# A change to a kernel

A Trainium2 kernel in Tile for eight cores. Each change is traced through the code before it is run; then its result is given, and at the end why.

## The inputs

From the reference program:

~~~python
D_MODEL = 1024
BATCH = 1
SEQ = 512
DEPTH = 2
H_ATTN = 8
D_ATTN = 64
ATTN_QK = H_ATTN * 2 * D_ATTN
ATTN_V = H_ATTN * 2 * D_ATTN
Q_BLOCK = 128
N_BUCKETS = 32
MAX_DISTANCE = 128
H_MLSTM = 4
DK_MLSTM = 128
DV_MLSTM = 256
MLSTM_QK = H_MLSTM * DK_MLSTM
MLSTM_V = H_MLSTM * DV_MLSTM
N_MLSTM_GATES = 4
CONV_WIDTH = 3
MLSTM_CHUNK = 64
D_FF = ((8 * D_MODEL // 3 + 255) // 256) * 256
EPS = 1e-6
SPLIT_SIZES = (ATTN_QK, ATTN_QK, ATTN_V, MLSTM_QK, MLSTM_QK, MLSTM_V, MLSTM_V,
               N_MLSTM_GATES * H_MLSTM, D_MODEL, D_MODEL)
D_IN = 2 * ATTN_QK + ATTN_V + 2 * MLSTM_QK + 2 * MLSTM_V + N_MLSTM_GATES * H_MLSTM + 2 * D_MODEL
kernel_name = 'hybrid_diffattn_mlstm_encoder'
_drawn_inputs = setup_float32
def setup_float32(seed: int = 0) -> dict:
    key = jax.random.key(0)
    ks = jax.random.split(key, 24)
    nrm = jax.random.normal
    D = D_MODEL
    def gain(k, n):
        return 1.0 + 0.05 * nrm(k, (DEPTH, n), jnp.float32)
    ib = 0.1 * nrm(ks[13], (DEPTH, 2, H_MLSTM), jnp.float32)
    fb = jnp.linspace(3.0, 6.0, H_MLSTM, dtype=jnp.float32) + 0.1 * nrm(ks[14], (DEPTH, 2, H_MLSTM), jnp.float32)
    return {
        'x': nrm(ks[0], (BATCH, SEQ, D), jnp.float32),
        'rel_bias': 0.5 * nrm(ks[1], (N_BUCKETS, H_ATTN), jnp.float32),
        'ln_mix_pre': gain(ks[2], D),
        'ln_mix_post': gain(ks[3], D),
        'ln_ffn_pre': gain(ks[4], D),
        'ln_ffn_post': gain(ks[5], D),
        'w_in': nrm(ks[6], (DEPTH, D, D_IN), jnp.float32) * D ** -0.5,
        'lambda_q1': 0.1 * nrm(ks[7], (DEPTH, D_ATTN), jnp.float32),
        'lambda_k1': 0.1 * nrm(ks[8], (DEPTH, D_ATTN), jnp.float32),
        'lambda_q2': 0.1 * nrm(ks[9], (DEPTH, D_ATTN), jnp.float32),
        'lambda_k2': 0.1 * nrm(ks[10], (DEPTH, D_ATTN), jnp.float32),
        'attn_subln': gain(ks[11], 2 * D_ATTN),
        'mlstm_conv': nrm(ks[12], (DEPTH, CONV_WIDTH, 2 * MLSTM_QK), jnp.float32) * CONV_WIDTH ** -0.5,
        'mlstm_gate_bias': jnp.concatenate([ib, fb], axis=1),
        'mlstm_norm': gain(ks[15], MLSTM_V),
        'w_branch_attn': nrm(ks[16], (DEPTH, ATTN_V, D), jnp.float32) * ATTN_V ** -0.5,
        'w_branch_mlstm': nrm(ks[17], (DEPTH, MLSTM_V, D), jnp.float32) * MLSTM_V ** -0.5,
        'w_out': nrm(ks[18], (DEPTH, D, D), jnp.float32) * D ** -0.5,
        'w_gate_up': nrm(ks[19], (DEPTH, D, 2 * D_FF), jnp.float32) * D ** -0.5,
        'w_down': nrm(ks[20], (DEPTH, D_FF, D), jnp.float32) * D_FF ** -0.5,
    }
def setup_float32(seed=0):
    import zlib
    import numpy as np
    out = dict(_drawn_inputs(seed))
    spreads = {}
    factors = {'lambda_q2': 3.392}
    for name, (base, spread) in spreads.items():
        noise = np.random.default_rng([zlib.crc32(name.encode()), seed]).standard_normal(out[name].shape)
        drawn = base * np.exp(spread * noise) if base else spread * noise
        out[name] = __import__('jax').numpy.asarray(drawn.astype(out[name].dtype))
    for name, factor in factors.items():
        out[name] = (out[name] * factor).astype(out[name].dtype)
    return out
def setup_inputs():
    return {k: jnp.asarray(v).astype(jnp.bfloat16) for k, v in setup_float32(0).items()}
~~~

## The kernel

This version passes the check below. Parts that the changes do not touch are left out, as marked.

~~~python
import math
from contextlib import nullcontext
import numpy as np
import ml_dtypes
import concourse.bass as bass
from concourse import mybir
BF = mybir.dt.bfloat16
F32 = mybir.dt.float32
I32 = mybir.dt.int32
ALU = mybir.AluOpType
ACT = mybir.ActivationFunctionType
CORES = ("core_a", "core_b", "hbm")
GROUPS = [list(range(8))]
DEPTH = 2
NH = 2
HT = 256
TOK = 32
EPS = 1e-6
def input_shard_spec():
    return {
        "rel_bias": (None, CORES),
        "w_branch_attn": (None, None, CORES),
        "w_branch_mlstm": (None, None, CORES),
        "w_out": (None, CORES, None),
        "w_down": (None, CORES, None),
        "mlstm_norm": (None, CORES),
        "mlstm_gate_bias": (None, None, ("core_a", "core_b")),
    }
def _bucket_onehot():
    rel = np.arange(1024) - 511
    n = np.abs(rel)
    thr = np.array([1, 2, 3, 4, 5, 6, 7, 8, 12, 16, 23, 32, 46, 64, 91])
    b = np.searchsorted(thr, n, side="right") + np.where(rel > 0, 16, 0)
    oh = np.zeros((32, 1024), np.float32)
    oh[b, np.arange(1024)] = 8.0
    return oh
def kernel(tc, ins, outs):
# ... lines 38 to 58 left out
    brow_d = nc.dram_tensor("brow_scratch", [1, 1024], BF)
    ET = mybir.EngineType
# ... lines 61 to 69 left out
    ):
        xr = ap_.tile([64, 1024], BF, name="xr")
        for hf in range(NH):
            nc.sync.dma_start(out=xr[hf * 32 : hf * 32 + 32, :], in_=ins["x"][0, bass.ds(pid_s * TOK + hf * HT, TOK), :])
        LN = ("ln_mix_pre", "ln_mix_post", "ln_ffn_pre", "ln_ffn_post")
        vec0_r = cp.tile([16, 128], BF, name="vec0_r")
        vecs_r = cp.tile([64, 128], BF, name="vecs_r")
        cbf = cp.tile([128, 4, 128], BF, name="cbf")
        nc.scalar.dma_start(out=cbf[:], in_=c_bf[:, :, :])
        nc.scalar.dma_start(out=vec0_r[:], in_=ins[LN[0]][:, :].rearrange("l (k p) -> (l k) p", p=128))
        IDB = cbf[:, 0, :]
        JB = cbf[:, 1, :]
        maskt = cbf[:, 2:4, :]
        def win(l, c0, idx=None):
            idx = pid_s if idx is None else idx
            return ins["w_in"][l, :, bass.ds(idx * 128 + c0, 128)].rearrange("(k p) c -> p k c", p=128)
        def alloc_in(l):
            w = {}
            for nm in ("aq", "ak", "mq", "mk"):
                w[nm] = wp.tile([128, 8, 128], BF, name=f"w_{nm}{l}", tag=f"w_{nm}")
            w["tok"] = wp.tile([128, 8, 388], BF, name=f"w_tok{l}", tag="w_tok")
            w["g16"] = wp.tile([128, 8, 16], BF, name=f"w_g16{l}", tag="w_g16")
            return w
        def load_tok(l, w):
            q = nc.sync
            q.dma_start(out=w["g16"][:], in_=ins["w_in"][l, :, 6144:6160].rearrange("(k p) c -> p k c", p=128))
            q.dma_start(out=w["tok"][:, :, 0:128], in_=win(l, 2048))
            q.dma_start(out=w["tok"][:, :, 128:256], in_=win(l, 4096))
            q.dma_start(out=w["tok"][:, :, 256:384], in_=win(l, 5120))
        def fix_gates(w):
            nc.vector.tensor_copy(
                w["tok"][:, :, 384:388].unsqueeze(3),
                w["g16"][:].rearrange("p k (g h) -> p k g h", h=4)[:, :, :, bass.ds(hd_v, 1)],
            )
        def load_qk(l, w, names):
            src = {"aq": win(l, 0), "ak": win(l, 1024), "mq": win(l, 3072, hd), "mk": win(l, 3584, hd)}
            for nm in names:
                nc.sync.dma_start(out=w[nm][:], in_=src[nm])
        def alloc_mix(l, w):
            for nm in ("ga", "gm", "bra", "brm"):
                w[nm] = wp.tile([128, 8, 128], BF, name=f"w_{nm}{l}", tag=f"w_{nm}")
            w["out"] = wp.tile([128, 1024], BF, name=f"w_out{l}", tag="w_out")
        def load_mix(l, w, names):
            src = {
                "ga": win(l, 6160), "gm": win(l, 7184),
                "bra": ins["w_branch_attn"][l].rearrange("(k p) c -> p k c", p=128),
                "brm": ins["w_branch_mlstm"][l].rearrange("(k p) c -> p k c", p=128),
                "out": ins["w_out"][l],
            }
            for nm in names:
                nc.sync.dma_start(out=w[nm][:], in_=src[nm])
        def alloc_ffn(l, w):
            w["gu"] = wp.tile([128, 8, 704], BF, name=f"w_gu{l}", tag="w_gu")
            w["dn"] = wp.tile([128, 3, 1024], BF, name=f"w_dn{l}", tag="w_dn")
        def load_ffn(l, w):
            q = nc.sync
            q.dma_start(out=w["gu"][:, :, 0:352], in_=ins["w_gate_up"][l, :, bass.ds(pid_s * 352, 352)].rearrange("(k p) c -> p k c", p=128))
            q.dma_start(out=w["gu"][:, :, 352:704], in_=ins["w_gate_up"][l, :, bass.ds(pid_s * 352 + 2816, 352)].rearrange("(k p) c -> p k c", p=128))
            q.dma_start(out=w["dn"][:, 0:2, :], in_=ins["w_down"][l, 0:256, :].rearrange("(k p) c -> p k c", p=128))
            q.dma_start(out=w["dn"][0:96, 2, :], in_=ins["w_down"][l, 256:352, :])
        def holds(w, names, src):
            for nm in names:
                if nm == "out":
                    spots = [w[nm][0:1, 0:1]]
                else:
                    at = {"tok": (0, 128, 256), "gu": (0, 352)}.get(nm, (0,))
                    spots = [w[nm][0:1, 0, c : c + 1] for c in at]
                    if nm == "dn":
                        spots.append(w[nm][0:1, 2, 0:1])
                for spot in spots:
                    nc.gpsimd.tensor_copy(spot, src)
        W = [alloc_in(0), alloc_in(1) if False else None]
        load_tok(0, W[0])
        for n_, nm in enumerate(LN[1:]):
            nc.scalar.dma_start(out=vecs_r[n_ * 16 : n_ * 16 + 16, :], in_=ins[nm][:, :].rearrange("l (k p) -> (l k) p", p=128))
# ... lines 145 to 149 left out
        gbr = cp.tile([1, DEPTH * 4], BF, name="gbr")
        nc.scalar.dma_start(out=gbr[:], in_=ins["mlstm_gate_bias"][:, :, :].rearrange("l g o -> o (l g)"))
        rb = cp.tile([32, 1], BF, name="rb")
        nc.scalar.dma_start(out=rb[:], in_=ins["rel_bias"][:, :])
        onehot = cp.tile([32, 1024], BF, name="onehot")
        nc.scalar.dma_start(out=onehot[:], in_=c_oh[:, :])
        cf = cp.tile([128, 4, 128], F32, name="cf")
        ident = cf[:, 0, :]
        ones_f = cf[:, 3, :]
        lamr = cp.tile([1, 4, DEPTH * 64], BF, name="lamr")
        for n_, nm in enumerate(("lambda_q1", "lambda_k1", "lambda_q2", "lambda_k2")):
            nc.scalar.dma_start(out=lamr[:, n_, :], in_=ins[nm][:, :].rearrange("(o l) d -> o (l d)", o=1))
        ones_b = cp.tile([128, 128], BF, name="ones_b")
        nc.vector.memset(ones_b[:], 1.0)
        mean_b = cp.tile([128, 128], BF, name="mean_b")
        nc.vector.memset(mean_b[:], 1.0 / 1024)
        one = cp.tile([128, 1], F32, name="one")
        nc.vector.memset(one[:], 1.0)
        onesr = cp.tile([1, 128], F32, name="onesr")
        nc.vector.memset(onesr[:], 1.0)
        epsr = cp.tile([1, TOK], F32, name="epsr")
        nc.vector.memset(epsr[:], EPS)
        xT = [ap_.tile([128, 8, TOK], F32, name=f"xT{hf}") for hf in range(NH)]
        vec0 = cp.tile([128, 16], F32, name="vec0")
        vecs = cp.tile([128, 64], F32, name="vecs")
        def gvec(nm, l):
            n_ = LN.index(nm)
            return vec0[:, l * 8 : l * 8 + 8] if n_ == 0 else vecs[:, (2 * n_ - 2 + l) * 8 : (2 * n_ - 2 + l) * 8 + 8]
        def rsqrt_of(dst, m, n, tag):
            P = dst.shape[0]
            y = wk.tile([P, n], F32, name=f"rs_y{tag}")
            t = wk.tile([P, n], F32, name=f"rs_t{tag}")
            nc.vector.tensor_scalar(y[:].bitcast(I32), m.bitcast(I32), -0.5, float(0x5F370000), op0=ALU.mult, op1=ALU.add)
            nc.vector.scalar_tensor_tensor(t[:], y[:], 0.6155076480504195, y[:], op0=ALU.mult, op1=ALU.mult)
            nc.vector.tensor_tensor(t[:], t[:], m, op=ALU.mult)
            nc.vector.scalar_tensor_tensor(t[:], t[:], -2.0450783982827136, t[:], op0=ALU.add, op1=ALU.mult)
            nc.vector.scalar_tensor_tensor(dst, t[:], 1.8799081414701022, y[:], op0=ALU.add, op1=ALU.mult)
        def rsqrt(dst, src, scale, n, tag):
            m = wk.tile([dst.shape[0], n], F32, name=f"rs_m{tag}")
            nc.vector.tensor_scalar(m[:], src, scale, EPS, op0=ALU.mult, op1=ALU.add)
            rsqrt_of(dst, m[:], n, tag)
        def bc_t(ap2):
            return ap2.unsqueeze(2).to_broadcast([128, 8, TOK])
        def bc_k(ap2):
            return ap2.unsqueeze(1).to_broadcast([128, 8, TOK])
        def normed(src3, g, dst, hook=None):
            sq = wk.tile([128, 8, TOK], BF, name="nsq")
            nc.vector.tensor_tensor(sq[:], src3, src3, op=ALU.mult)
            ps = pav.tile([128, TOK], F32, name="av")
# ... lines 199 to 201 left out
            t = wk.tile([128, 8, TOK], F32, name="pn")
# ... lines 203 to 205 left out
            r = wk.tile([128, TOK], F32, name="nr")
            rsqrt_of(r[:], ps[:], TOK, "n")
            nc.vector.tensor_tensor(dst, t[:], bc_k(r[:]), op=ALU.mult)
        def post_norm(yT, hf, g, padded=None):
            t = wk.tile([128, 8, TOK], F32, name="pn2")
            normed(yT[:], g, t[:])
            if padded is None:
                nc.vector.tensor_tensor(xT[hf][:], xT[hf][:], t[:], op=ALU.add)
            else:
                z = padded[:]
                dst = bass.AP(tensor=z.tensor, offset=z.offset, ap=[list(z.ap[0]), [257, 4], [128, 2], [4, TOK]])
                x4, t4 = (v[:].rearrange("p (q c) t -> p q c t", c=2) for v in (xT[hf], t))
                nc.vector.tensor_tensor(dst, x4, t4, op=ALU.add)
        def pre_norm(hf, g, hook=None):
            ho = wk.tile([128, TOK, 8], BF, name="hown")
            normed(xT[hf][:], g, ho[:].rearrange("p t k -> p k t"), hook)
            return ho
        def gather_start(*pairs, stream=None):
            with tc.collective(replica_groups=GROUPS, shared_outs=[d for d, _ in pairs], sems=len(pairs), stream=stream) as cc:
                waits = []
                for (d, x), recv in zip(pairs, cc.sems):
                    inc = cc.remote_dma_broadcast_einops(d, x, remote_sem=recv, repeat="R p f -> S p R f")
                    waits.append((cc, recv, inc, d))
            def wait():
                for cc, recv, inc, d in waits:
                    cc.wait_inc(recv, inc, acquire=[d])
            return wait
        class Exchange:
            def __init__(self, outs_, stream):
                self.block = tc.collective(replica_groups=GROUPS, shared_outs=outs_, sems=len(outs_), stream=stream)
                self.cc = self.block.__enter__()
                self.sems = iter(self.cc.sems)
            def gather(self, dst, src):
                recv = next(self.sems)
                inc = self.cc.remote_dma_broadcast_einops(dst, src, remote_sem=recv, repeat="R p f -> S p R f")
                return lambda: self.cc.wait_inc(recv, inc, acquire=[dst])
            def gather_h(self, t, ho):
                return self.gather(t[:].rearrange("p r t k -> p r (t k)"), ho[:].rearrange("p t k -> p (t k)"))
            def close(self):
                self.block.__exit__(None, None, None)
        def rs_start(hf):
            dst, src = yT[hf][:], part[hf][:]
            with tc.collective(
                replica_groups=GROUPS, shared_outs=[dst], shared_ins=[src], sems=1, stream=f"rs{hf}"
            ) as cc:
                (recv,) = cc.sems
                inc = cc.remote_dma_broadcast_einops(
                    dst, src.rearrange("p m (s t) -> p m s t", s=8), remote_sem=recv,
                    reduce="R p m S t -> S p m t", op=ALU.add,
                )
            return lambda: cc.wait_inc(recv, inc, acquire=[dst], acquire_for_writing=[src])
        def flat2(t):
            return t[:].rearrange("p r t k -> p r (t k)")
        def gather_h(t, ho):
            return gather_start((flat2(t), ho[:].rearrange("p t k -> p (t k)")))
        def h_tile(name, hf):
            return ap_.tile([128, 8, TOK, 8], BF, name=f"{name}{hf}", tag=f"{name}{hf}")
        def warm(n, pool=pav, name="av"):
            ps = pool.tile([128, 512], F32, name=name)
            for _ in range(n):
                nc.tensor.matmul(ps[:], IDB, tbias[:, 0:512], start=True, stop=True)
        def flat(t):
            return t[:].rearrange("p r t k -> p (r t) k")
        alloc_mix(0, W[0])
        alloc_ffn(0, W[0])
        with tc.manual_schedule(**ordered):
            v0ps = psc.tile([128, 16], BF, name="s")
            xtp = psc.tile([128, 8, 64], BF, name="s")
# ... lines 274 to 280 left out
            start = Exchange([t[:].rearrange("p r t k -> p r (t k)") for t in cur], None)
            wait0 = start.gather_h(cur[0], ho)
            nc.vector.tensor_copy(xT[1][:], xtp[:, :, 32:64])
            ho = pre_norm(1, gvec("ln_mix_pre", 0))
            wait1 = start.gather_h(cur[1], ho)
            start.close()
            wait0()
# ... lines 288 to 295 left out
            vps = psc.tile([128, 64], BF, name="s")
# ... lines 297 to 299 left out
        for hf in range(NH):
            t = cp.tile([128, 8, 128], BF, name=f"xz{hf}")
            nc.gpsimd.memset(t[:], 0.0)
            xz.append(t)
        zi = cp.tile([128, 4, 33], F32, name="zi")
        nc.vector.memset(zi[:], 0.0)
        ex = cp.tile([128, 2, 4], F32, name="ex")
        nc.vector.memset(ex[:], 0.0)
        M = cp.tile([33, 512], BF, name="M")
        nc.vector.memset(M[:], 0.0)
        vM = cp.tile([128, 4, 129], BF, name="vM")
        nc.vector.memset(vM[:, :, 128:129], 1.0)
        raws = []
        for nm in ("mqp", "mkp"):
            t = cp.tile([128, 514], BF, name=nm)
# ... lines 315 to 317 left out
        def inproj(l):
            w = W[l]
            a = dict(
                qT=ap_.tile([128, 512], BF, name="qT"), kT=ap_.tile([128, 512], BF, name="kT"),
                vA=ap_.tile([128, 4, 128], BF, name="vA"), sgo=ap_.tile([128, 4, 132], F32, name="sgo"),
                G=ap_.tile([128, 4, 4], F32, name="G"),
                tga=ap_.tile([128, 512], BF, name="tga"), tgm=ap_.tile([128, 512], BF, name="tgm"),
            )
            def copy(on_act, dst, src):
                if on_act:
                    nc.scalar.activation(dst, src, ACT.Copy)
                else:
                    nc.vector.tensor_copy(dst, src)
            def proj_steps(nm, hf, ps):
                def step(k):
                    return lambda: nc.tensor.matmul(
                        ps, w[nm][:, k, :], flat(cur[hf])[:, :, k], start=(k == 0), stop=(k == 7)
                    )
                return [step(k) for k in range(8)]
            def projT(nm, hf):
                ps = pp.tile([128, HT], F32, name="pp")[:]
                for step in proj_steps(nm, hf, ps):
                    step()
                return ps
            def tok_steps(b, ps):
                hf, b2 = divmod(b, 2)
                def step(k):
                    def go():
                        lhs = flat(cur[hf])[:, b2 * 128 : b2 * 128 + 128, k]
                        nc.tensor.matmul(ps, lhs, w["tok"][:, k, 0 : ps.shape[1]], start=(k == 0), stop=(k == 7))
                        if k == 0 and hf == 0:
                            nc.tensor.matmul(
                                ps[:, 384:388], ones_b[0:1, :], gbr[:, 4 * l : 4 * l + 4], start=False, stop=False,
                                skip_group_check=True,
                            )
                    return go
                return [step(k) for k in range(8)]
            def tok_evac(b, ps, on_act):
                if b < 2:
                    copy(True, a["G"][:, b, :], ps[:, 384:388])
                nc.scalar.activation(a["sgo"][:, b, 0 : ps.shape[1] - 256], ps[:, 256:], ACT.Tanh, scale=0.5)
                copy(on_act, vM[:, b, 0:128], ps[:, 128:256])
                copy(on_act, a["vA"][:, b, :], ps[:, 0:128])
            def tok(b):
                ps = pp.tile([128, 388], F32, name="pp")[:]
                for step in tok_steps(b, ps):
                    step()
                tok_evac(b, ps, True)
            def raw(n_, hf):
                copy(True, raws[n_][:, 1 + hf * HT : 1 + (hf + 1) * HT], projT(("mq", "mk")[n_], hf))
            def qk_evac(nm, hf, ps, on_act):
                copy(on_act, a["qT" if nm == "aq" else "kT"][:, hf * HT : (hf + 1) * HT], ps)
            def aq(hf):
                qk_evac("aq", hf, projT("aq", hf), True)
            def ak(hf):
                qk_evac("ak", hf, projT("ak", hf), True)
            def gates0():
                ps = pav.tile([128, 2, 4], F32, name="av")
                for b2 in range(2):
                    for k in range(8):
                        lhs = flat(cur[1])[:, b2 * 128 : b2 * 128 + 128, k]
                        nc.tensor.matmul(ps[:, b2, :], lhs, w["tok"][:, k, 384:388], start=(k == 0), stop=False)
                    nc.tensor.matmul(
                        ps[:, b2, :], ones_b[0:1, :], gbr[:, 4 * l : 4 * l + 4], start=False, stop=True
                    )
                nc.vector.tensor_copy(a["G"][:, 2:4, :], ps[:])
            fab = wk.tile([128, 4, 2], F32, name="fab")
            lf = wk.tile([128, 2, 4], F32, name="lf")
            def log_gates(hf):
                bs = slice(2 * hf, 2 * hf + 2)
                x = a["G"][:, bs, 2:4]
                nc.vector.scalar_tensor_tensor(fab[:, bs, :], x, -1.0, x, op0=ALU.mult, op1=ALU.min)
                nc.scalar.activation(fab[:, bs, :], fab[:, bs, :], ACT.Exp)
                nc.scalar.activation(fab[:, bs, :], fab[:, bs, :], ACT.Ln, bias=one[:, 0:1])
                nc.vector.scalar_tensor_tensor(
                    lf[:, :, bs].rearrange("p d b -> p b d"), x, 0.0, fab[:, bs, :], op0=ALU.min, op1=ALU.subtract
                )
            def gates1():
                zero = zi[:, 0, 1:2].to_broadcast([128, 3])
                nc.vector.tensor_tensor_scan(ex[:, 0, 1:4], zero, lf[:, 0, 0:3], 0.0, op0=ALU.add, op1=ALU.add)
                nc.vector.tensor_tensor_scan(ex[:, 1, 2::-1], zero, lf[:, 1, 3:0:-1], 0.0, op0=ALU.add, op1=ALU.add)
                a["lf"] = lf
            a["qm"] = ap_.tile([128, 512], BF, name="qm")
            a["km"] = ap_.tile([128, 512], BF, name="km")
            def conv(n_, hf):
                lo, hi = (0, 255) if hf == 0 else (255, 512)
                c = psc.tile([128, hi - lo], F32, name="s")
# ... lines 405 to 408 left out
                th = wk.tile([128, 257], BF, name="convt")
                nc.scalar.activation(th[:, 0 : hi - lo], c[:], ACT.Tanh, scale=0.5)
                dst = (a["qm"], a["km"])[n_]
                def silu():
                    nc.vector.scalar_tensor_tensor(
                        dst[:, lo:hi], th[:, 0 : hi - lo], 1.0, c[:], op0=ALU.add, op1=ALU.mult
                    )
                return silu
            def gates_out(hf, which):
                sl = slice(hf * HT, (hf + 1) * HT)
                nm, dst = (("ga", a["tga"]), ("gm", a["tgm"]))[which]
                nc.scalar.activation(dst[:, sl], projT(nm, hf), ACT.Tanh, scale=0.5)
            def gates2():
                F = pav.tile([128, 2, 4], F32, name="av")
                for d in range(2):
                    nc.tensor.matmul(F[:, d, :], cf[:, 1 + d, :], a["lf"][:, d, :], start=True, stop=False)
                    nc.tensor.matmul(F[:, d, :], ones_f, ex[:, d, :], start=False, stop=True)
                a["F"] = F
            def gates3():
                F = a["F"]
                a_c = ap_.tile([128, 2, 4], F32, name="a_c")
                Fs = ap_.tile([128, 2, 4], F32, name="Fs")
                nc.vector.tensor_copy(Fs[:], F[:])
                nc.vector.tensor_tensor(a_c[:], a["G"][:, :, 0:2].rearrange("p b d -> p d b"), Fs[:], op=ALU.subtract)
                nc.vector.tensor_copy(zi[:, :, 0:33:32], a_c[:].rearrange("p d b -> p b d"))
                ar = pp.tile([33, 512], F32, name="pp")
                for b in range(4):
                    nc.tensor.transpose(ar[:, b * 128 : (b + 1) * 128], zi[:, b, :], ident)
                a.update(a_c=a_c, Fs=Fs, ar=ar)
            a.update(proj_steps=proj_steps, tok_steps=tok_steps, tok_evac=tok_evac, qk_evac=qk_evac)
            a.update(gates0=gates0, gates_out=gates_out, gates1=gates1, gates2=gates2, gates3=gates3, conv=conv, projT=projT, tok=tok, raw=raw, aq=aq, ak=ak, log_gates=log_gates)
            return a
        def log_set():
            nc.scalar.preload_act_table_set("natural_log_exp_and_others")
            A["log_gates"](0)
        def second_half():
            A["gates0"]()
            A["log_gates"](1)
            A["raw"](0, 1)
            A["gates1"]()
            A["gates2"]()
            A["raw"](1, 1)
            nc.scalar.preload_act_table_set("exp_and_others")
            A["gates3"]()
            A["silu"] = [A["conv"](n_, 1) for n_ in range(2)]
        with tc.manual_schedule(**ordered):
            convd = cp.tile([128, DEPTH, 6, 128], BF, name="convd")
            for l in range(DEPTH):
                for c in range(6):
                    col = (48 if c < 3 else 54) + 3 * l + c % 3
                    nc.vector.tensor_scalar(convd[:, l, c, :], IDB, vecs[:, col : col + 1], None, op0=ALU.mult)
            mnorm = cp.tile([128, DEPTH], F32, name="mnorm")
            nc.vector.tensor_scalar(mnorm[:], vecs[:, 60:62], 0.5, None, op0=ALU.mult)
            subln = cp.tile([128, DEPTH], F32, name="subln")
# ... lines 463 to 465 left out
            brow = cp.tile([1, 1024], BF, name="brow")
            for n_ in range(2):
                bps = psc.tile([1, 512], F32, name="s")
# ... lines 469 to 471 left out
            tflip = cp.tile([128, 896], BF, name="tflip")
            nc.scalar.dma_start(out=tflip[:], in_=bass.AP(tensor=brow_d, offset=0, ap=[[1, 128], [1, 896]]))
            A = inproj(0)
# ... lines 475 to 484 left out
            lamp = cp.tile([1, 2, DEPTH, 64], F32, name="lamp")
# ... lines 486 to 489 left out
            lams = cp.tile([1, 2 * DEPTH], F32, name="lams")
            nc.vector.tensor_reduce(lams[:], lamp[:].rearrange("o n l d -> o (n l) d"), axis=mybir.AxisListType.X, op=ALU.add)
            lame = cp.tile([1, 2 * DEPTH], F32, name="lame")
            nc.scalar.activation(lame[:], lams[:], ACT.Exp)
            lamd = cp.tile([1, DEPTH], F32, name="lamd")
            nc.vector.tensor_tensor(lamd[:], lame[:, DEPTH : 2 * DEPTH], lame[:, 0:DEPTH], op=ALU.subtract)
            lps = pav.tile([128, DEPTH], F32, name="av")
            nc.tensor.matmul(lps[:], ones_f[0:1, :], lamd[:], start=True, stop=True)
            nlam = cp.tile([128, DEPTH], F32, name="nlam")
# ... lines 499 to 502 left out
            tbias = cp.tile([128, 896], BF, name="tbias")
            for n_ in range(2):
                bps2 = psc.tile([128, 448], F32, name="s")
# ... lines 506 to 508 left out
        for l in range(DEPTH):
# ... lines 510 to 514 left out
            P, NMX, SM, O, OSS = {}, {}, {}, {}, {}
            def att_mm(qb, pool, name):
                NMX[qb] = []
                for c in range(2):
                    s = pool.tile([128, 512], F32, name=name)
                    nc.tensor.matmul(
                        s[:], qT[c * 64 : c * 64 + 64, qb * 128 : (qb + 1) * 128], kT[c * 64 : c * 64 + 64, :],
                        start=True, stop=True,
                    )
                    NMX[qb].append(s)
            def att_max(qb):
                P[qb] = ap_.tile([128, 2, 512], BF, name=f"p{qb}")
                SM[qb] = wk.tile([128, 2], F32, name="smx")
                nmx = wk.tile([128, 2], F32, name="nmx")
                for c in range(2):
                    sb_ = wk.tile([128, 512], F32, name="sb")
                    nc.vector.tensor_tensor_reduce(
                        out=sb_[:], in0=NMX[qb][c][:], in1=tbias[:, 384 - 128 * qb : 896 - 128 * qb], scale=-0.125,
                        scalar=1e30, op0=ALU.add, op1=ALU.min, accum_out=nmx[:, c : c + 1],
                    )
                    nc.scalar.activation(
                        P[qb][:, c, :], sb_[:], ACT.Exp, scale=-1.0, bias=nmx[:, c : c + 1],
                        accum_out=SM[qb][:, c : c + 1],
                    )
            def att_s(qb):
                att_mm(qb, psc, "s")
                att_max(qb)
            def att_t(qb):
                p, sm = P[qb], SM[qb]
                rr = ap_.tile([128, 2], F32, name=f"rr{qb}")
                cc_ = wk.tile([128, 1], F32, name="ccf")
                dg = wk.tile([128, 128], BF, name="dgl")
                nc.vector.reciprocal(rr[:], sm[:])
                nc.vector.scalar_tensor_tensor(
                    cc_[:], rr[:, 1:2], nlam[:, l : l + 1], sm[:, 0:1], op0=ALU.mult, op1=ALU.mult
                )
                nc.vector.tensor_scalar(dg[:], IDB, cc_[:], None, op0=ALU.mult)
                tp = psc.tile([128, 4, 128], F32, name="s")
                for kb in range(4):
                    ks = slice(kb * 128, (kb + 1) * 128)
                    nc.tensor.matmul(tp[:, kb, :], p[:, 0, ks], IDB, start=True, stop=False)
                    nc.tensor.matmul(tp[:, kb, :], p[:, 1, ks], dg[:], start=False, stop=True)
                paT = wk.tile([128, 4, 128], BF, name="paT")
                nc.scalar.activation(paT[:], tp[:], ACT.Copy)
                O[qb] = (paT, rr)
            def att_v(qb):
                paT, rr = O[qb]
                o = pav.tile([128, 128], F32, name="av")
                for kb in range(4):
                    nc.tensor.matmul(o[:], paT[:, kb, :], vA[:, kb, :], start=(kb == 0), stop=(kb == 3))
                oj = wk.tile([128, 128], BF, name="oj")
                if qb % 2 == 0:
                    OSS[qb // 2] = wk.tile([128, 2], F32, name="oss")
                nc.scalar.activation(
                    oj[:], o[:], ACT.Square, scale=rr[:, 0:1], accum_out=OSS[qb // 2][:, qb % 2 : qb % 2 + 1]
                )
                O[qb] = (o, rr)
            aG = [ap_.tile([128, 8, HT], BF, name=f"aG{hf}") for hf in range(NH)]
            def att_piece(hf):
                ors = wk.tile([128, 2], F32, name="ors")
                rsqrt(ors[:], OSS[hf][:], 1.0 / 128, 2, "o")
                tp2 = pp.tile([128, 2, 128], BF, name="pp")
                for b2 in range(2):
                    o, rr = O[hf * 2 + b2]
                    an = wk.tile([128, 128], BF, name="an")
                    nc.vector.tensor_scalar(an[:], o[:], rr[:, 0:1], ors[:, b2 : b2 + 1], op0=ALU.mult, op1=ALU.mult)
                    nc.tensor.transpose(tp2[:, b2, :], an[:], IDB)
                aT = wk.tile([128, HT], BF, name="aT")
# ... lines 583 to 595 left out
            S = {}
            for silu in A["silu"]:
                silu()
            for jb in (1, 2, 0, 3):
                pool, name = (pav, "av") if jb == 3 else (psc, "s")
                S[jb] = pool.tile([128, 512], F32, name=name)
            def scores(jb):
                nc.tensor.matmul(S[jb][:], km[:, jb * 128 : (jb + 1) * 128], qm[:], start=True, stop=True)
            mb = [pp.tile([128, 512], F32, name="pp") for _ in range(2)]
            spare = pp.tile([128, 512], F32, name="pp")
            ws = [[None] * 4 for _ in range(2)]
            fl = ap_.tile([128, 2, 4], F32, name="fl")
            def max_rows(d):
                nc.tensor.matmul(mb[d][:], ones_b[32 * d : 32 * d + 1, :], M[32 * d : 32 * d + 1, :], start=True, stop=True)
            def mask(d, jb):
                nc.tensor.matmul(
                    mb[d][:, jb * 128 : jb * 128 + 128], IDB, maskt[:, d, :], start=False, stop=True, skip_group_check=True
                )
            WT = {}
            def span(d, jb):
                return slice(jb * 128, 512) if d == 0 else slice(0, jb * 128 + 128)
            def weights_exp(d, jb):
                WT[d] = wk.tile([128, 512], F32, name=f"wt{d}")
                full = span(d, jb)
                nc.scalar.activation(WT[d][:, full], mb[d][:, full], ACT.Exp, scale=-1.0, bias=a_c[:, d, jb : jb + 1])
            def weights_mul(d, jb):
                full = span(d, jb)
                wst = ap_.tile([128, 512], BF, name=f"ws{d}{jb}")
                nc.vector.scalar_tensor_tensor(
                    wst[:, full], S[jb][:, full], 0.25 * 128 ** -0.5, WT[d][:, full], op0=ALU.mult, op1=ALU.mult
                )
                ws[d][jb] = wst
            gates_out = A["gates_out"]
            late = pav.tile([128, 512], F32, name="av")
# ... lines 630 to 634 left out
            def filler(n):
                for _ in range(n):
                    next(fill)()
# ... lines 638 to 671 left out
            weights_exp(0, 3)
            A["tok_evac"](3, spare[:, 0:384], False)
            A["qk_evac"]("aq", 1, qk1[0], True)
            weights_mul(1, 1)
            mask(1, 0)
# ... lines 677 to 680 left out
            weights_mul(1, 0)
            A["qk_evac"]("ak", 1, qk1[1], True)
            nc.scalar.activation(fl[:], fl[:], ACT.Exp, scale=-1.0)
            ssG = ap_.tile([128, 8, 4], F32, name="ssG")
            mG = [ap_.tile([128, 8, HT], BF, name=f"mG{hf}") for hf in range(NH)]
            hG2 = [h_tile("hH", hf) for hf in range(NH)]
            part = [ap_.tile([128, 8, HT], BF, name=f"part{hf}") for hf in range(NH)]
            yT = [ap_.tile([128, 8, TOK], BF, name=f"yT{hf}") for hf in range(NH)]
            mixes = Exchange([ssG[:], mG[0][:], aG[0][:], mG[1][:]], "m")
            send = mixes.gather
            hm = ap_.tile([128, 4, 128], BF, name="hm")
            hss = ap_.tile([128, 4], F32, name="hss")
            den = wk.tile([128, 4, 2], F32, name="den")
            den2 = wk.tile([128, 4, 2], F32, name="den2")
            AV = [None] * 4
            for ib, pool, name in ((3, pp, "pp"), (0, pav, "av"), (2, pp, "pp"), (1, pav, "av")):
                av = pool.tile([128, 2, 129], F32, name=name)
# ... lines 698 to 706 left out
            GT = {}
            def gate_mm(nm, hf, pool, name):
                ps = pool.tile([128, HT], F32, name=name)
                for step in A["proj_steps"](nm, hf, ps[:]):
                    step()
                GT[nm, hf] = ps
            def gate_tanh(nm, hf):
                dst = tga if nm == "ga" else tgm
                nc.scalar.activation(dst[:, hf * HT : (hf + 1) * HT], GT[nm, hf][:], ACT.Tanh, scale=0.5)
# ... lines 716 to 719 left out
            for pr in (order4[0:2], order4[2:4]):
# ... lines 721 to 727 left out
                for ib in pr:
                    hts[ib] = ap_.tile([128, 128], F32, name=f"ht{ib}")
                    nc.scalar.activation(hts[ib][:], AV[ib][:, 0, 0:128], ACT.Copy, scale=den[:, ib, 0:1])
            for ib in order4:
                hu = ap_.tile([128, 128], F32, name=f"hu{ib}")
# ... lines 733 to 735 left out
                hj = wk.tile([128, 128], BF, name="oj")
                nc.scalar.activation(hj[:], hu[:], ACT.Square, scale=1.0 / 16, accum_out=hss[:, ib : ib + 1])
                hus[ib] = hu
            wait_ss = send(ssG[:], hss[:])
            gate_tanh("ga", 0)
            att_max(0)
            gate_tanh("gm", 0)
            att_mm(1, psc, "s")
            gate_mm("ga", 1, pav, "av")
            att_mm(2, pp, "pp")
            gate_mm("gm", 1, psc, "s")
            for ib in range(4):
                nc.vector.scalar_tensor_tensor(hm[:, ib, :], sgo[:, ib, 0:128], 1.0, hus[ib][:], op0=ALU.add, op1=ALU.mult)
            att_max(1)
            gate_tanh("ga", 1)
            gate_tanh("gm", 1)
            att_t(0)
            att_t(1)
            att_v(0)
            wait_ss()
            pair = wk.tile([128, 1, 4], F32, name="pair")
            nc.vector.scalar_tensor_tensor(
                pair[:], ssG[:, bass.ds(hd_v * 2, 1), :], EPS, ssG[:, bass.ds(hd_v * 2 + 1, 1), :],
                op0=ALU.add, op1=ALU.add,
            )
            hrs = wk.tile([128, 4], F32, name="hrs")
            rsqrt_of(hrs[:], pair[:, 0, :], 4, "h")
            att_v(1)
            mT = wk.tile([128, NH, HT], BF, name="mT")
            hn = wk.tile([128, 4, 128], BF, name="hn")
            def mix_m(hf):
                pm_ = pp.tile([128, HT], F32, name="pp")
                for k in range(8):
                    nc.tensor.matmul(pm_[:], w["brm"][:, k, :], mG[hf][:, k, :], start=(k == 0), stop=(k == 7))
                return pm_
            def mix_a(hf):
                pa_ = pp.tile([128, HT], F32, name="pp")
                for k in range(8):
                    nc.tensor.matmul(pa_[:], w["bra"][:, k, :], aG[hf][:, k, :], start=(k == 0), stop=(k == 7))
                return pa_
            def m_piece(hf):
                tp2 = pp.tile([128, 2, 128], BF, name="pp")
                for b in (hf * 2, hf * 2 + 1):
                    nc.vector.tensor_scalar(hn[:, b, :], hm[:, b, :], hrs[:, b : b + 1], None, op0=ALU.mult)
                    nc.tensor.transpose(tp2[:, b % 2, :], hn[:, b, :], IDB)
                nc.scalar.activation(
                    mT[:, hf, :], tp2[:].rearrange("p a b -> p (a b)"), ACT.Copy, scale=mnorm[:, l : l + 1]
                )
                return mG[hf][:], mT[:, hf, :]
# ... lines 785 to 796 left out
            wait_a0()
            def evac_part(dst, ps, m2, act_only=False):
                if act_only or m2 % 2 == 0:
                    nc.scalar.activation(dst, ps, ACT.Copy, scale=0.5)
                else:
                    nc.vector.tensor_scalar(dst, ps, 0.5, None, op0=ALU.mult)
            def mix_merge(hf, pa_, pm_):
                sl = slice(hf * HT, (hf + 1) * HT)
                t1 = wk.tile([128, HT], F32, name="mg1")
                t2 = wk.tile([128, HT], F32, name="mg2")
                mg = wk.tile([128, HT], BF, name="mg")
                nc.vector.scalar_tensor_tensor(t2[:], tgm[:, sl], 1.0, pm_[:], op0=ALU.add, op1=ALU.mult)
                nc.vector.scalar_tensor_tensor(t1[:], tga[:, sl], 1.0, pa_[:], op0=ALU.add, op1=ALU.mult)
                nc.vector.tensor_tensor(mg[:], t1[:], t2[:], op=ALU.add)
                return mg
            def mix_out(hf, mg):
                for m2 in range(4):
                    ps = pp.tile([128, 2, HT], F32, name="pp")
                    for m in range(2):
                        mm = m2 * 2 + m
                        nc.tensor.matmul(ps[:, m, :], w["out"][:, mm * 128 : (mm + 1) * 128], mg[:], start=True, stop=True)
                    evac_part(part[hf][:, m2 * 2 : m2 * 2 + 2, :], ps[:], m2, hf == 1)
                return rs_start(hf)
            ACTS = {}
            def ffn_mm(hf, m):
                n_ = 128 if m < 2 else 96
                pg = pp.tile([128, HT], F32, name="pp")
                pu = pp.tile([128, HT], F32, name="pp")
                for off, ps in ((0, pg), (352, pu)):
                    for k in range(8):
                        nc.tensor.matmul(
                            ps[0:n_, :], w["gu"][:, k, off + m * 128 : off + m * 128 + n_], flat(hG2[hf])[:, :, k],
                            start=(k == 0), stop=(k == 7),
                        )
                return n_, pg, pu
            def ffn_act(hf, m, n_, pg, pu):
                if m == 0:
                    ACTS[hf] = wk.tile([128, 3, HT], BF, name="ffact")
                act = ACTS[hf]
                th = wk.tile([128, HT], BF, name="ffth")
                t1 = wk.tile([128, HT], F32, name="fft1")
                nc.scalar.activation(th[0:n_, :], pg[0:n_, :], ACT.Tanh, scale=0.5)
                nc.vector.scalar_tensor_tensor(t1[0:n_, :], th[0:n_, :], 1.0, pg[0:n_, :], op0=ALU.add, op1=ALU.mult)
                nc.vector.tensor_tensor(act[0:n_, m, :], t1[0:n_, :], pu[0:n_, :], op=ALU.mult)
            def ffn_up(hf, ms):
                for m in ms:
                    ffn_act(hf, m, *ffn_mm(hf, m))
            def ffn_down(hf, ms):
                act = ACTS[hf]
                for m2 in ms:
                    ps = pp.tile([128, 2, HT], F32, name="pp")
                    for m in range(2):
                        mm = m2 * 2 + m
                        for k in range(3):
                            n_ = 128 if k < 2 else 96
                            nc.tensor.matmul(
                                ps[:, m, :], w["dn"][0:n_, k, mm * 128 : (mm + 1) * 128], act[0:n_, k, :],
                                start=(k == 0), stop=(k == 2),
                            )
                    evac_part(part[hf][:, m2 * 2 : m2 * 2 + 2, :], ps[:], m2, hf == 1)
                if 3 in ms:
                    return rs_start(hf)
# ... lines 859 to 868 left out
            w0()
            post_norm(yT[0], 0, gvec("ln_mix_post", l))
            wait_a1()
            pa_ = mix_a(1)
            mgs = []
            ho = pre_norm(0, gvec("ln_ffn_pre", l), lambda: mgs.append(mix_merge(1, pa_, pm_)))
            g0 = mixes.gather_h(hG2[0], ho)
            mixes.close()
            w1 = mix_out(1, mgs[0])
            warm(6)
            g0()
            if nxt:
                W[l + 1] = alloc_in(l + 1)
                holds(W[l + 1], ("g16", "tok"), hG2[0][0:1, 0, 0, 0:1])
                load_tok(l + 1, W[l + 1])
            ffn_up(0, (0, 1))
            w1()
            post_norm(yT[1], 1, gvec("ln_mix_post", l))
            up2 = ffn_mm(0, 2)
            ho = pre_norm(1, gvec("ln_ffn_pre", l), lambda: ffn_act(0, 2, *up2))
            g1 = gather_h(hG2[1], ho)
            g1()
            hN = [h_tile("hG" if nxt else "oG", hf) for hf in range(NH)]
            if nxt:
                holds(W[l + 1], ("mq",), hG2[1][0:1, 0, 0, 0:1])
                load_qk(l + 1, W[l + 1], ("mq",))
            w0 = ffn_down(0, (0, 1, 2, 3))
            ffn_up(1, (0, 1, 2))
            w0()
            if nxt:
                fix_gates(W[l + 1])
                alloc_mix(l + 1, W[l + 1])
                alloc_ffn(l + 1, W[l + 1])
                holds(W[l + 1], ("mk", "aq", "ak", "ga", "gm"), yT[0][0:1, 0, 0:1])
                load_qk(l + 1, W[l + 1], ("mk", "aq", "ak"))
                load_mix(l + 1, W[l + 1], ("ga", "gm"))
            post_norm(yT[0], 0, gvec("ln_ffn_post", l), None if nxt else xz[0])
            def last(hf):
                ops_ = psc.tile([128, 256], F32, name="s")
                for c in range(2):
                    for q in range(4):
                        nc.tensor.matmul(
                            ops_[:, c * 128 : c * 128 + 128], xz[hf][:, 2 * q + c, :], IDB, start=(q == 0), stop=(q == 3)
                        )
                oo = wk.tile([128, 256], BF, name="oo")
                nc.vector.tensor_copy(oo[:], ops_[:])
                oG = hN[hf][:].rearrange("p r t k -> p r (t k)")
                return oG, gather_start((oG, oo[:]))
            def store(hf, oG):
                nc.sync.dma_start(
                    out=out[0, hf * HT : (hf + 1) * HT, :].rearrange("(r t) (q f) -> (t q) r f", t=TOK, q=4),
                    in_=oG,
                )
# ... lines 922 to 924 left out
            if nxt:
# ... lines 926 to 930 left out
                A = inproj(l + 1)
                warm(9)
                A["tok"](0)
                post_norm(yT[1], 1, gvec("ln_ffn_post", l))
                A["tok"](1)
                A["raw"](0, 0)
                ho = pre_norm(1, gvec("ln_mix_pre", l + 1))
                g1 = gather_h(cur[1], ho)
                A["raw"](1, 0)
                A["conv"](0, 0)()
                A["conv"](1, 0)()
                A["aq"](0)
                A["ak"](0)
                log_set()
                warm(3)
                g1()
                rest = ("brm", "bra", "out", "gu", "dn")
                holds(W[l + 1], rest, cur[1][0:1, 0, 0, 0:1])
                load_mix(l + 1, W[l + 1], ("brm", "bra", "out"))
                load_ffn(l + 1, W[l + 1])
                second_half()
            else:
                w1 = ffn_down(1, (2, 3))
                oG0, g0 = last(0)
                w1()
                g0()
                store(0, oG0)
                post_norm(yT[1], 1, gvec("ln_ffn_post", l), xz[1])
                oG1, g1 = last(1)
                g1()
# ... lines 961 to 963 left out
~~~

## The check

Each version is built for the chip and then run in the instruction-level simulator with its race detector on. The run must end, and the outputs must be finite and agree with the reference within bounds. A version can fail by a data race, a semaphore race, a deadlock, NaN or inf, wrong values, a read of memory that it has not written, or a refusal by the build. The simulator fills memory that was never written with NaN and refuses most reads of bytes that still belong to an earlier tile. Tile gives a tile its slot at its first write; tiles of one tag take their slots in the order in which the code first writes them, while other ready work may be reordered; a deadlock over slots is found when the kernel is built.

## Change 1, to the kernel above

~~~diff
--- before.py
+++ after.py
@@ -105,10 +105,10 @@
             src = {"aq": win(l, 0), "ak": win(l, 1024), "mq": win(l, 3072, hd), "mk": win(l, 3584, hd)}
             for nm in names:
                 nc.sync.dma_start(out=w[nm][:], in_=src[nm])
-        def alloc_mix(l, w):
-            for nm in ("ga", "gm", "bra", "brm"):
-                w[nm] = wp.tile([128, 8, 128], BF, name=f"w_{nm}{l}", tag=f"w_{nm}")
-            w["out"] = wp.tile([128, 1024], BF, name=f"w_out{l}", tag="w_out")
+        def alloc_mix(l, w, names=("ga", "gm", "bra", "brm", "out")):
+            for nm in names:
+                shape = [128, 1024] if nm == "out" else [128, 8, 128]
+                w[nm] = wp.tile(shape, BF, name=f"w_{nm}{l}", tag=f"w_{nm}")
         def load_mix(l, w, names):
             src = {
                 "ga": win(l, 6160), "gm": win(l, 7184),
@@ -138,7 +138,7 @@
                         spots.append(w[nm][0:1, 2, 0:1])
                 for spot in spots:
                     nc.gpsimd.tensor_copy(spot, src)
-        W = [alloc_in(0), alloc_in(1) if False else None]
+        W = [alloc_in(0), None]
         load_tok(0, W[0])
         for n_, nm in enumerate(LN[1:]):
             nc.scalar.dma_start(out=vecs_r[n_ * 16 : n_ * 16 + 16, :], in_=ins[nm][:, :].rearrange("l (k p) -> (l k) p", p=128))
@@ -363,8 +363,16 @@
                 for step in tok_steps(b, ps):
                     step()
                 tok_evac(b, ps, True)
+            def raw_steps(n_, hf):
+                ps = pp.tile([128, HT], F32, name="pp")[:]
+                return ps, proj_steps(("mq", "mk")[n_], hf, ps)
+            def raw_evac(n_, hf, ps):
+                copy(True, raws[n_][:, 1 + hf * HT : 1 + (hf + 1) * HT], ps)
             def raw(n_, hf):
-                copy(True, raws[n_][:, 1 + hf * HT : 1 + (hf + 1) * HT], projT(("mq", "mk")[n_], hf))
+                ps, steps = raw_steps(n_, hf)
+                for step in steps:
+                    step()
+                raw_evac(n_, hf, ps)
             def qk_evac(nm, hf, ps, on_act):
                 copy(on_act, a["qT" if nm == "aq" else "kT"][:, hf * HT : (hf + 1) * HT], ps)
             def aq(hf):
@@ -435,7 +443,7 @@
                 for b in range(4):
                     nc.tensor.transpose(ar[:, b * 128 : (b + 1) * 128], zi[:, b, :], ident)
                 a.update(a_c=a_c, Fs=Fs, ar=ar)
-            a.update(proj_steps=proj_steps, tok_steps=tok_steps, tok_evac=tok_evac, qk_evac=qk_evac)
+            a.update(raw_steps=raw_steps, raw_evac=raw_evac, proj_steps=proj_steps, tok_steps=tok_steps, tok_evac=tok_evac, qk_evac=qk_evac)
             a.update(gates0=gates0, gates_out=gates_out, gates1=gates1, gates2=gates2, gates3=gates3, conv=conv, projT=projT, tok=tok, raw=raw, aq=aq, ak=ak, log_gates=log_gates)
             return a
         def log_set():
@@ -445,9 +453,14 @@
             A["gates0"]()
             A["log_gates"](1)
             A["raw"](0, 1)
+            ps, steps = A["raw_steps"](1, 1)
+            for step in steps[0:4]:
+                step()
             A["gates1"]()
             A["gates2"]()
-            A["raw"](1, 1)
+            for step in steps[4:8]:
+                step()
+            A["raw_evac"](1, 1, ps)
             nc.scalar.preload_act_table_set("exp_and_others")
             A["gates3"]()
             A["silu"] = [A["conv"](n_, 1) for n_ in range(2)]
@@ -681,6 +694,10 @@
             weights_mul(1, 0)
             A["qk_evac"]("ak", 1, qk1[1], True)
             nc.scalar.activation(fl[:], fl[:], ACT.Exp, scale=-1.0)
+            if nxt:
+                W[l + 1] = alloc_in(l + 1)
+                load_qk(l + 1, W[l + 1], ("mq", "mk"))
+                load_tok(l + 1, W[l + 1])
             ssG = ap_.tile([128, 8, 4], F32, name="ssG")
             mG = [ap_.tile([128, 8, HT], BF, name=f"mG{hf}") for hf in range(NH)]
             hG2 = [h_tile("hH", hf) for hf in range(NH)]
@@ -749,6 +766,11 @@
             att_max(1)
             gate_tanh("ga", 1)
             gate_tanh("gm", 1)
+            if nxt:
+                alloc_mix(l + 1, W[l + 1], ("ga",))
+                holds(W[l + 1], ("aq", "ak", "ga"), ssG[0:1, 0, 0:1])
+                load_qk(l + 1, W[l + 1], ("aq", "ak"))
+                load_mix(l + 1, W[l + 1], ("ga",))
             att_t(0)
             att_t(1)
             att_v(0)
@@ -878,30 +900,24 @@
             warm(6)
             g0()
             if nxt:
-                W[l + 1] = alloc_in(l + 1)
-                holds(W[l + 1], ("g16", "tok"), hG2[0][0:1, 0, 0, 0:1])
-                load_tok(l + 1, W[l + 1])
+                alloc_mix(l + 1, W[l + 1], ("gm", "brm", "bra", "out"))
+                holds(W[l + 1], ("gm", "brm", "bra", "out"), hG2[0][0:1, 0, 0, 0:1])
+                load_mix(l + 1, W[l + 1], ("gm", "brm", "bra", "out"))
             ffn_up(0, (0, 1))
             w1()
             post_norm(yT[1], 1, gvec("ln_mix_post", l))
             up2 = ffn_mm(0, 2)
-            ho = pre_norm(1, gvec("ln_ffn_pre", l), lambda: ffn_act(0, 2, *up2))
+            ho = pre_norm(1, gvec("ln_ffn_pre", l))
             g1 = gather_h(hG2[1], ho)
+            ffn_act(0, 2, *up2)
             g1()
             hN = [h_tile("hG" if nxt else "oG", hf) for hf in range(NH)]
-            if nxt:
-                holds(W[l + 1], ("mq",), hG2[1][0:1, 0, 0, 0:1])
-                load_qk(l + 1, W[l + 1], ("mq",))
             w0 = ffn_down(0, (0, 1, 2, 3))
             ffn_up(1, (0, 1, 2))
             w0()
             if nxt:
                 fix_gates(W[l + 1])
-                alloc_mix(l + 1, W[l + 1])
                 alloc_ffn(l + 1, W[l + 1])
-                holds(W[l + 1], ("mk", "aq", "ak", "ga", "gm"), yT[0][0:1, 0, 0:1])
-                load_qk(l + 1, W[l + 1], ("mk", "aq", "ak"))
-                load_mix(l + 1, W[l + 1], ("ga", "gm"))
             post_norm(yT[0], 0, gvec("ln_ffn_post", l), None if nxt else xz[0])
             def last(hf):
                 ops_ = psc.tile([128, 256], F32, name="s")
@@ -944,9 +960,7 @@
                 log_set()
                 warm(3)
                 g1()
-                rest = ("brm", "bra", "out", "gu", "dn")
-                holds(W[l + 1], rest, cur[1][0:1, 0, 0, 0:1])
-                load_mix(l + 1, W[l + 1], ("brm", "bra", "out"))
+                holds(W[l + 1], ("gu", "dn"), cur[1][0:1, 0, 0, 0:1])
                 load_ffn(l + 1, W[l + 1])
                 second_half()
             else:
~~~

### Trace

1. The diff, hunk by hunk.
 - `alloc_mix` takes a `names` list; tags and shapes stay `w_ga`, `w_gm`, `w_bra`, `w_brm` as [128, 8, 128] and `w_out` as [128, 1024].
 - `W = [alloc_in(0), None]` is only a respelling.
 - `raw` is split into `raw_steps` and `raw_evac`, using one `pp` tile.
 - `second_half` runs four `mk` matmuls, then `gates1` and `gates2`, then the other four.
 - After the `fl` exponential, `alloc_in(l + 1)` and unheld loads of mq, mk, g16 and tok are added.
 - After `gate_tanh("gm", 1)`, `ga` is allocated, `holds(("aq", "ak", "ga"), ssG[0:1, 0, 0:1])` is added, and aq, ak and ga are loaded.
 - After `g0()`, the loads of gm, brm, bra and out replace `load_tok`.
 - `ffn_act(0, 2, *up2)` moves out of the hook to after `gather_h`.
 - The older holds and loads of mq, mk, aq, ak, ga, gm, brm, bra and out go away.
 - The last hold covers gu and dn only.

2. `alloc_mix`: the default tuple gives the call `alloc_mix(0, W[0])` all five names. For layer 1, `("ga",)` plus `("gm", "brm", "bra", "out")` again makes five, each created once. Every name is allocated before its `load_mix`.

3. `raw_steps`: does the interrupted accumulation lose its partial sum? The group is `start=(k == 0)`, `stop=(k == 7)`. Steps 0 to 3 run, then `gates2` writes F in a `pav` tile, then steps 4 to 7 run. The Trainium skill's PSUM page says a first matmul clears bits only in its own 2 KiB bank, and PSUM tiles are padded to a bank. F is a different tile, so the mk bits stay set. The `pp` order remains raw(0,1), raw(1,1), `ar`. The evacuation follows step 7 and precedes `conv(1, 1)`.

4. Unheld loads: could they overwrite layer 0 weights still in use? The last reads of mq and mk are in `second_half` (or its layer 0 counterpart). Tok is read by the filler and by `gates0`, with `tok_evac(3, ...)` printed before this point. W[0]'s g16 is read only by `fix_gates`. The filler's exact consumption is in omitted lines, but the evacuation of `spare` in the printed code needs those matmuls traced first. If a tag has one slot, the DMA waits on the release of the earlier tile, whose accessors are all earlier in the code. No cycle appears: the sync queue then waits only on earlier PE work.

5. Where is `nxt` set? The printed code shows no definition, and lines 510 to 514 at the loop head are left out. Nothing follows from that either way.

6. The hold with `ssG`: who writes `ssG[0:1, 0, 0:1]` before the GpSimd copy reads it? `ssG` is created with `ap_.tile([128, 8, 4], F32, name="ssG")`, and no memset or local engine instruction in the printed text fills it. It is the first entry of `Exchange([ssG[:], mG[0][:], ...], "m")`, filled by `wait_ss = send(ssG[:], hss[:])`.

7. `send` is `gather`: it starts `remote_dma_broadcast_einops(dst, src, remote_sem=recv, repeat="R p f -> S p R f")` and returns a lambda. That lambda, `cc.wait_inc(recv, inc, acquire=[dst])`, is the only place that waits for the eight contributions. Index [0, 0, 0] lies in rank 0's slice, so on cores 1 to 7 the bytes come from core 0.

8. The order of the code at l = 0, the only layer with `nxt` when DEPTH is 2:
 - `send(ssG, hss)`;
 - `gate_tanh("ga", 0)`, `att_max(0)`, and so on to `gate_tanh("gm", 1)`;
 - the new `holds`, four-byte reads of `ssG` on GpSimd, one each for aq, ak and ga;
 - `att_t(0)`, `att_t(1)`, `att_v(0)`;
 - `wait_ss()`.
 The three reads therefore come before the acquire.

9. Does something else order the read after the arrival? The aq copy otherwise depends on the release of W[0]'s aq, whose consumers finished earlier. The ga copy depends on `gate_mm("ga", 1)`. Neither of these is tied to `recv`. Tile's generated waits come from earlier accesses in the code, and `acquire=[dst]` comes later. The DMA page of the Trainium skill says that data has landed only at the full completion count, so a broadcast having been issued gives no order. The `ssG` read stands unordered against core 0's write.

10. Does the value matter? The spot written is `w[nm][0:1, 0, 0:1]`, and the later load covers it whole, so a bad value would not stay in the weights. Wrong output values are thus not the mark of this fault; the unordered access is. If the copy runs before arrival, it also reads bytes that no one has yet written, since this is `ssG`'s first use.

11. Comparison with the other holds: `hG2[0]` is read after `g0()`, and `cur[1]` after `g1()`. Both sources sit behind their `wait_inc`. The removed `yT[0]` hold sat after `w0()`. So only the new one precedes its wait.

12. Later moves: gm, brm, bra and out are loaded after `g0()`. Their last layer 0 reads are `gate_mm("gm", 1)`, `mix_m`, `mix_a(1)` and `mix_out(1, mgs[0])`, all above. The omitted lines hold the `mix_m` calls, yet `pm_` is consumed by the merge before `mix_out`.

13. `ffn_act(0, 2, *up2)`: pg and pu stay open across `pre_norm(1)`, whose statistics tile is printed as `pav`. No `pp` allocation is printed between, and the omitted part of `normed` is not guessed at. ACTS[0] chunk 2 is written before `ffn_down(0, ...)` reads it. Calling `pre_norm` with no hook is an already supported default.

14. `fix_gates(W[l + 1])` reads g16, now loaded earlier, and writes tok columns 384 to 388, disjoint from the loads at 0 to 384. Layer 1's `tok` comes after. mq, mk, aq, ak and ga are all loaded before layer 1 reads them. gu and dn are still allocated by `alloc_ffn` ahead of the final hold.

15. Legality of the new copies: the source is an SBUF fp32 [1, 1] and the destination a bf16 [1, 1] on partition 0, with no PSUM involved, which GpSimd may do.

16. Weighing: the `ssG` read before `wait_ss()` is unordered with a remote write on every schedule. Its companion, a read of never written bytes, depends on arrival time, and the builder's treatment of a lent tile is unknown. The forecast is a data race between GpSimd's hold copy and the incoming broadcast into `ssG`, with an unwritten read as the next likeliest form.

Verdict before the run: it fails with a data race (chance of passing: 9 in 100).

### Result

The version failed with a data race.

~~~text
concourse.bass_interp.WorkerRaceCondition: Worker process crashed during simulation: 1 (exit code 1), 2 (exit code 1), 3 (exit code 1), 4 (exit code 1), 5 (exit code 1), 6 (exit code 1), 7 (exit code 1), 8 (exit code 1)
Worker 1 raised bass_rust.RaceCondition: Multi-core race on ssG_645: prior op issued by core 0, current op issued by core 0 (detected on core 0)
READ(ssG_645) without proper synchronization with prior op WRITE(ssG_645) that updates collective_2_88 to 2, but this READ only waited on collective_2_88 >= 0.
Prior Instruction I-743 :  PL RemoteDMABroadcastHostgenTriggerAnt wait:S[monotonic_254]>=R[Pool_monotonic_254_cnt] out=[dt.float32@ssG_645_set:[[32, 128], [1, 32]]] in=[dt.float32@hss_658_set:[[4, 128], [1, 4]]] contiguous_bytes=16 remote_sem=103 remote_sem_name=collective_2_88 local_sem_update=SyncUpdate(sync_type='semaphore', id=109, ant_name='DMAHOSTGEN0_88', update_mode='sem-add-imm', update_value=16, update_reg=None) src_stride_d=0 src_stride_i=262144 src_stride_j=0 dst_stride_s=16 dst_stride_i=262144 dst_stride_j=0 dim_i=128 dim_j=1 dst_shared=False cce=0 cce_dtype=0 replica_group_size=8 [cut]
Current Instruction I-797 :  PL TensorCopy wait:S[DMAHW4_88]>=64 out=[dt.bfloat16@w_aq1_633_set:[[1024, 1], [1, 1]]] in=[dt.float32@ssG_645_set:[[32, 1], [1, 1]]]  update:S[Pool_88]++1 layer=timed_kernel
Prior Instruction Traceback:
File "kernel.py", line 756, in kernel
wait_ss = send(ssG[:], hss[:])
File "kernel.py", line 240, in gather
inc = self.cc.remote_dma_broadcast_einops(dst, src, remote_sem=recv, repeat="R p f -> S p R f")
~~~

## Trying a fix

Steps 8 and 9 found this: I-797, the hold's `TensorCopy` into `w_aq1_633`, reads `ssG_645` before `wait_ss()`. It waited on `collective_2_88` >= 0, the write I-743 updates it to 2. The read must follow `acquire=[dst]`; the aq, ak and ga holds therefore move behind it.

~~~diff
--- before.py
+++ after.py
@@ -767,4 +767,8 @@
             gate_tanh("ga", 1)
             gate_tanh("gm", 1)
+            att_t(0)
+            att_t(1)
+            att_v(0)
+            wait_ss()
             if nxt:
                 alloc_mix(l + 1, W[l + 1], ("ga",))
@@ -772,8 +776,4 @@
                 load_qk(l + 1, W[l + 1], ("aq", "ak"))
                 load_mix(l + 1, W[l + 1], ("ga",))
-            att_t(0)
-            att_t(1)
-            att_v(0)
-            wait_ss()
             pair = wk.tile([128, 1, 4], F32, name="pair")
             nc.vector.scalar_tensor_tensor(
~~~

All three copies now follow the acquire and wait for all eight pushes, 16 in all. Pool may stand at the aq copy, but every core sends `hss` earlier in the code, so no cycle is seen. Tiles, tags and load counts stay the same. The remaining risk is a fault in the other moved loads or in `ffn_act` that this early stop hid, or one that rests on left-out lines. Chance of passing: 85 in 100.

The patched version passed the check.

The run confirms that nothing else stops this version in the check, though it tests no hunk alone and the patched version was not run on a chip. The patch cures the fault with a real wait. It gives up the early start of the aq, ak and ga loads, which can no longer overlap the wait for `ssG`, and Pool stands at the first copy until the count is in. The printed code shows no other hold before its wait.

## Why change 1 failed

The rule that decides the case is a settled point about eight cores: `cc.wait_inc` by default executes nothing, and of this core's accesses of the `acquire=` buffers it binds only those that come after it in the code. Pool order between the trigger and the copy does not help, since issuing the trigger lands no data. Before the change, `ssG` had no printed reader above `wait_ss()`.

The copied element is only a placeholder, which `load_qk` and `load_mix` overwrite. On a chip the early read would change no result, so only the checker objects.

The trace in hindsight. Right cause. Steps 6 to 9 decided it, and they hold apart from one phrase in step 7.

Step 7 is false in "is the only place that waits for the eight contributions": the lambda executes nothing. It announces a count of 16 that later accesses of `ssG` wait for, and the kernel's end waits for it too.

Step 4 is false in "the sync queue then waits only on earlier PE work": `fix_gates` reads g16 with `nc.vector.tensor_copy`, so with one slot the g16 load also waits on VectorE. That work is earlier in the code too, so still no cycle appears.

The companion in step 16, a read of unwritten bytes, was not seen as a separate failure; the patched version rules it out, since its holds follow `wait_ss()`.

Step 4 rested partly on left-out filler lines and step 12 on left-out `mix_m` calls. The patched version keeps those loads where the change put them, and its pass bears both out as far as the check goes.

To carry over. When a read is added or moved earlier and its source is a buffer filled by a remote broadcast, check that it stands after the `wait_inc` that names that buffer in `acquire=`, even if the read is a hold whose value is thrown away.
